# A change to a kernel

A Trainium2 kernel in Tile. Each change is traced through the code before it is run; then its result is given, and at the end why.

## The inputs

From the reference program:

~~~python
D_MODEL = 1024
BATCH = 1
SEQ = 1024
DEPTH = 1
CHUNK = 64
Q_BLOCK = 128
FOX_HEADS = 8
FOX_HEAD_DIM = 64
FOX_WIDTH = FOX_HEADS * FOX_HEAD_DIM
DIFF_HEADS = 4
DIFF_HEAD_DIM = 64
DIFF_V_DIM = 2 * DIFF_HEAD_DIM
DIFF_WIDTH = DIFF_HEADS * DIFF_V_DIM
N_BRANCH = 2
IN_COLS = 3 * FOX_WIDTH + FOX_HEADS + 3 * DIFF_WIDTH + N_BRANCH * D_MODEL
N_GROUPS = 4
EXPERTS_PER_GROUP = 8
N_EXPERTS = N_GROUPS * EXPERTS_PER_GROUP
TOP_K_EXPERT = 2
D_EXPERT = D_MODEL // 2
MOE_BLOCK = 128
EPS = 1e-6
kernel_name = "fox_diffattn_hiermoe_hybrid_block"
_drawn_inputs = setup_inputs
def setup_inputs(seed: int = 0) -> dict:
    key = jax.random.key(seed)
    ks = jax.random.split(key, 24)
    n = jax.random.normal
    f = jnp.float32
    L = DEPTH
    return {
        "x": n(ks[0], (BATCH, SEQ, D_MODEL), f),
        "g_mix": 1.0 + 0.01 * n(ks[1], (L, D_MODEL), f),
        "w_in": n(ks[2], (L, D_MODEL, IN_COLS), f) * D_MODEL ** -0.5,
        "b_fgate": 1.0 + 0.5 * n(ks[3], (L, FOX_HEADS), f),
        "b_gate": 0.1 * n(ks[4], (L, N_BRANCH * D_MODEL), f),
        "lam_q1": 0.1 * n(ks[5], (L, DIFF_HEAD_DIM), f),
        "lam_k1": 0.1 * n(ks[6], (L, DIFF_HEAD_DIM), f),
        "lam_q2": 0.1 * n(ks[7], (L, DIFF_HEAD_DIM), f),
        "lam_k2": 0.1 * n(ks[8], (L, DIFF_HEAD_DIM), f),
        "g_subln": 1.0 + 0.01 * n(ks[9], (L, DIFF_V_DIM), f),
        "w_pa": n(ks[10], (L, FOX_WIDTH, D_MODEL), f) * FOX_WIDTH ** -0.5,
        "w_pb": n(ks[11], (L, DIFF_WIDTH, D_MODEL), f) * DIFF_WIDTH ** -0.5,
        "w_o": n(ks[12], (L, D_MODEL, D_MODEL), f) * D_MODEL ** -0.5,
        "g_moe": 1.0 + 0.01 * n(ks[13], (L, D_MODEL), f),
        "w_group": n(ks[14], (L, D_MODEL, N_GROUPS), f) * D_MODEL ** -0.5,
        "b_group": 0.01 * n(ks[15], (L, N_GROUPS), f),
        "w_expert": n(ks[16], (L, D_MODEL, N_EXPERTS), f) * D_MODEL ** -0.5,
        "b_expert": 0.01 * n(ks[17], (L, N_GROUPS, EXPERTS_PER_GROUP), f),
        "w1": n(ks[18], (L, N_EXPERTS, D_MODEL, D_EXPERT), f) * D_MODEL ** -0.5,
        "w3": n(ks[19], (L, N_EXPERTS, D_MODEL, D_EXPERT), f) * D_MODEL ** -0.5,
        "w2": n(ks[20], (L, N_EXPERTS, D_EXPERT, D_MODEL), f) * D_EXPERT ** -0.5,
        "g_final": 1.0 + 0.01 * n(ks[21], (D_MODEL,), f),
    }
def setup_inputs(seed=0):
    import zlib
    import numpy as np
    out = dict(_drawn_inputs(seed))
    spreads = {}
    factors = {'g_mix': 2.918,
     'lam_q1': 8.0,
     'g_subln': 4.982,
     'g_moe': 2.984,
     'b_group': 8.0,
     'b_expert': 5.699,
     'g_final': 5.491}
    for name, (base, spread) in spreads.items():
        noise = np.random.default_rng([zlib.crc32(name.encode()), seed]).standard_normal(out[name].shape)
        drawn = base * np.exp(spread * noise) if base else spread * noise
        out[name] = __import__('jax').numpy.asarray(drawn.astype(out[name].dtype))
    for name, factor in factors.items():
        out[name] = (out[name] * factor).astype(out[name].dtype)
    return out
~~~

## The kernel

This version passes the check below. Parts that the changes do not touch are left out, as marked.

~~~python
import math
from contextlib import ExitStack
import concourse.bass as bass
import concourse.tile as tile
from concourse import mybir
from concourse._compat import with_exitstack
F32 = mybir.dt.float32
F32R = mybir.dt.float32r
BF16 = mybir.dt.bfloat16
I32 = mybir.dt.int32
AF = mybir.ActivationFunctionType
OP = mybir.AluOpType
AX = mybir.AxisListType
PSUM = bass.MemoryType.PSUM
S = 1024
D = 1024
NT = S // 128
KC = D // 128
FOX_H = 8
DIFF_H = 4
N_EXP = 32
N_GRP = 4
PER_GRP = 8
D_EXP = 512
EPS = 1e-6
NEG = -1e30
# ... lines 27 to 33 stand in the diff
def split(nc, hi, lo, src, scale=None):
    if scale is None:
        nc.scalar.activation(hi, src, AF.Copy)
        nc.vector.tensor_tensor(lo, src, f32(hi), op=OP.subtract)
    else:
        nc.scalar.activation(hi, src, AF.Copy, scale=scale)
        nc.vector.scalar_tensor_tensor(lo, src, scale, f32(hi), op0=OP.mult, op1=OP.subtract)
class Block:
    def __init__(self, ctx, tc, a):
        self.ctx, self.tc, self.nc, self.a = ctx, tc, tc.nc, a
        self.dbg = {}
    def pool(self, st, name, bufs=1, **kw):
        return st.enter_context(self.tc.tile_pool(name=name, bufs=bufs, reuse_waits="tile", **kw))
    def dram(self, name, shape, dt):
        return self.tc.dram_tile(shape, dt, name=name)
    def constants(self):
# ... lines 50 to 53 left out
        self.ident = c.tile([128, 128], F32, name="ident")
        nc.vector.tensor_scalar(self.ident, jp, 0.0, None, op0=OP.is_equal)
# ... lines 56 to 59 left out
        self.before = c.tile([128, 128], BF16, name="before")
        nc.vector.tensor_scalar(self.before, jp, 0.0, None, op0=OP.is_gt)
# ... lines 62 to 79 left out
        for i in range(2):
            nc.vector.scalar_tensor_tensor(lt[:, 2 * i], lt[:, 2 * i], 1.0, lt[:, 2 * i + 1],
                                           op0=OP.mult, op1=OP.mult, accum_out=ls[:, i:i + 1])
# ... lines 83 to 86 left out
    def bcast(self, ap, n=128):
        ap = ap if len(ap.shape) == 1 else ap.rearrange(
            " ".join("abcd"[:len(ap.shape)]) + " -> (" + " ".join("abcd"[:len(ap.shape)]) + ")")
        return bass.AP(tensor=ap.tensor, offset=ap.offset, ap=[[0, n], [1, ap.shape[0]]])
    def rstd(self, pool, ss, n, tag):
        nc = self.nc
        m = pool.tile([128, 1], F32, name=tag + "m")
        nc.vector.tensor_scalar(m, ss, 1.0 / n, EPS, op0=OP.mult, op1=OP.add)
        r = pool.tile([128, 1], F32, name=tag + "r")
        nc.gpsimd.tensor_tensor(r, m, self.mhalf[:, 0:1], op=OP.pow)
# ... lines 97 to 105 stand in the diff
        with ExitStack() as st:
            wp = self.pool(st, "wv", 2)
            xp = self.pool(st, "xs", 2)
            gp = self.pool(st, "gm", 1)
            pp = self.pool(st, "pz1", 2, space=PSUM)
            gm = gp.tile([128, D], F32, name="gm")
            W = {}
            def load_w(c):
                c0, w = ((C_FV, 256), (C_FV + 256, 264), (C_DV, 256), (C_DV + 256, 256))[c]
                raw = wp.tile([128, KC, 264], F32, name="wraw")
                hi = wp.tile([128, KC, 264], F32R, name="whi")
                lo = wp.tile([128, KC, 264], F32R, name="wlo")
                src = a["w_in"][0].rearrange("(c p) n -> p c n", p=128)
                for k in range(0, KC, 4):
                    nc.sync.dma_start(raw[:, k:k + 4, :w], src[:, k:k + 4, c0:c0 + w])
                    split(nc, hi[:, k:k + 4, :w], lo[:, k:k + 4, :w], raw[:, k:k + 4, :w])
                W[c] = hi, lo, w
            def norm(t):
                xt = xp.tile([128, D], F32, name="xt")
# ... lines 125 to 128 left out
                ss = xp.tile([128, 1], F32, name="ss")
# ... lines 130 to 133 left out
                    ps = pp.tile([128, 4, 128], F32, name="pt")
# ... lines 135 to 138 left out
            def values(c, t):
                hi, lo, w = W[c]
                ps = pp.tile([128, 264], F32, name="pv")
                tk = slice(t * 128, (t + 1) * 128)
# ... lines 143 to 146 left out
                nh, dv = (4, 64) if c < 2 else (2, 128)
                vs = xp.tile([128, 512], F32R, name="vs", bufs=3)
                v = vs.rearrange("p (h s d) -> p h s d", h=nh, s=2)
                src = ps[:, :256].rearrange("p (h d) -> p h d", h=nh)
# ... lines 151 to 167 left out
    def stage_forget(self):
        nc = self.nc
        self.fscr = self.dram("fscr", [FOX_H, S], F32)
        with ExitStack() as st:
            p = self.pool(st, "fg")
            pp = self.pool(st, "pfg", space=PSUM)
# ... lines 174 to 189 left out
            nc.vector.tensor_scalar(tri, ji, 0.0, None, op0=OP.is_ge)
            ps = pp.tile([64, S], F32, name="pf")
            for hb in range(2):
                js = [j for j in range(NT) if j * 128 < (hb + 1) * 512]
                for j in js:
                    k0 = max(hb * 512, j * 128)
                    nc.tensor.matmul(ps[:, k0:(hb + 1) * 512], st_[:, j], tri[:, k0 - j * 128:(hb + 1) * 512 - j * 128],
                                     start=(j == 0), stop=(j == js[-1]))
            t1 = p.tile([8, S], F32, name="t1")
            nc.scalar.activation(t1, ps[32:40], AF.Copy)
            nc.vector.scalar_tensor_tensor(t1, ps[0:8], -1.0, t1, op0=OP.mult, op1=OP.subtract)
            nc.sync.dma_start(self.fscr, t1)
    def z2_setup(self, st):
        self.qscr_f = self.dram("qscr_f", [FOX_H, 128, S], F32)
        self.kscr_f = self.dram("kscr_f", [FOX_H, 128, S], F32)
# ... lines 205 to 213 stand in the diff
        raw = self.wzp.tile([128, KC, 128], F32, name="zraw")
        hi = self.wzp.tile([128, KC, 128], F32R, name="zhi")
        lo = self.wzp.tile([128, KC, 128], F32R, name="zlo")
        nc.sync.dma_start(raw, src[:, :, c0:c0 + 128])
        nc.scalar.activation(hi, raw, AF.Copy)
        nc.gpsimd.tensor_tensor(lo, raw, f32(hi), op=OP.subtract)
        for hb in range(2):
            tk = slice(hb * 512, (hb + 1) * 512)
            ps = self.ppz.tile([128, 512], F32, name="pz")
            for k in range(KC):
                nc.tensor.matmul(ps, hi[:, k], self.hT[0][:, k, tk], start=(k == 0), stop=False)
                nc.tensor.matmul(ps, hi[:, k], self.hT[1][:, k, tk], start=False, stop=False)
                nc.tensor.matmul(ps, lo[:, k], self.hT[0][:, k, tk], start=False, stop=(k == KC - 1))
            sh = self.szp.tile([128, 512], F32, name="sh")
# ... lines 228 to 230 left out
            else:
                sl = self.szp.tile([128, 512], F32, name="sl")
# ... lines 233 to 240 left out
    def z2_gates(self):
        for j in range(16):
            self.z2_chunk(C_G + 128 * j, "g", self.gscr, j)
    def att_setup(self, st):
        nc = self.nc
        self.oscr = [self.dram(f"oscr{s}", [D, S], F32) for s in range(2)]
# ... lines 247 to 249 left out
        self.vp = self.pool(st, "v", 3)
        self.tp = self.pool(st, "te", 4)
        self.ptp = self.pool(st, "PT", 3)
        self.sp = self.pool(st, "small", 8)
# ... lines 254 to 260 stand in the diff
        n = (i + 1) * 128
        t = self.tp.tile([128, S], F32, name="te")
        nm = None
        for c0 in range(0, n, 512):
            w = min(512, max(256, n - c0))
            v = min(512, n - c0)
            ps = self.pps.tile([128, 512], F32, name="ps")
# ... lines 268 to 272 left out
            m = self.sp.tile([128, 1], F32, name="nm")
            nc.vector.tensor_tensor_reduce(out=t[:, c0:c0 + v], in0=ps[:, :v], in1=bias[:, c0:c0 + v], scale=-1.0,
                                           scalar=3.0e38 if nm is None else nm, op0=OP.add, op1=OP.min, accum_out=m)
# ... lines 276 to 289 left out
            ps = self.ppt.tile([128, 4, 128], F32, name="pt")
# ... lines 291 to 310 left out
    def store_o(self, row, m, hb, o32):
        nc = self.nc
        hi = self.op.tile([128, 512], F32R, name="ohi")
        lo = self.op.tile([128, 512], F32R, name="olo")
# ... lines 315 to 317 left out
    def fox_head(self, h):
# ... lines 319 to 322 left out
        V = None
        for hb in range(2):
            Q, Qx = self.load_q(self.qscr_f, h, hb)
            if V is None:
                V = self.vp.tile([128, NT, 128], F32R, name="v")
                nc.sync.dma_start(f32(V), self.vscr_f.rearrange("(b p) h d -> p b h d", p=128)[:, :, h])
            po = self.ppo.tile([128, 512], F32, name="po")
# ... lines 330 to 341 left out
            pr = self.ppt.tile([128, 512], F32, name="pt")
# ... lines 343 to 363 left out
    def diff_head(self, h):
# ... lines 365 to 368 left out
        V = None
        for hb in range(2):
            Q = [self.load_q(self.qscr_d, 2 * h + c, hb) for c in range(2)]
            if V is None:
                V = []
                for s in range(2):
                    V.append(self.vp.tile([128, NT, 128], F32R, name="v"))
                    nc.sync.dma_start(f32(V[s]), self.vscr_d.rearrange("(b p) h d -> p b h d", p=128)
                                      [:, :, h, s * 128:(s + 1) * 128])
            po = self.ppo.tile([128, 512], F32, name="po")
# ... lines 379 to 395 left out
            sq = self.op.tile([128, 512], F32, name="sq", bufs=1)
            nc.scalar.activation(sq, po, AF.Square)
            pr = self.ppt.tile([128, 512], F32, name="pt")
            for b in range(4):
                nc.tensor.matmul(pr[:, b:b + 1], sq[:, b * 128:(b + 1) * 128], self.ones1, start=True, stop=True)
            ms = self.sp.tile([128, 4], F32, name="ms")
            nc.vector.scalar_tensor_tensor(ms, pr[:, 0:4], 1.0 / 128, rsum, op0=OP.mult, op1=OP.add)
            rc = self.sp.tile([128, 4], F32, name="rc")
            nc.gpsimd.tensor_tensor(rc, ms, self.mhalf[:, 0:4], op=OP.pow)
            pr2 = self.ppt.tile([128, 512], F32, name="pt")
            self.row_bcast(pr2, rc, 128)
            rb = self.op.tile([128, 512], F32, name="rb", bufs=1)
            nc.scalar.activation(rb, pr2, AF.Copy)
# ... lines 409 to 508 stand in the diff
        nc.sync.dma_start(self.tbl.rearrange("(e s) c -> e (s c)", e=N_EXP), flat)
        nc.sync.dma_start(self.tbl_o.rearrange("(e s) c -> e (s c)", e=N_OVF), flat[:N_OVF])
        self.io32 = p.tile([128, 32], F32, name="io32")
        nc.gpsimd.iota(self.io32, pattern=[[1, 32]], base=0, channel_multiplier=0, allow_small_or_imprecise_dtypes=True)
        self.tok2 = p.tile([128, NT, 2], F32, name="tok2")
        nc.gpsimd.iota(self.tok2, pattern=[[128, NT], [S, 2]], base=0, channel_multiplier=1,
                       allow_small_or_imprecise_dtypes=True)
        self.pos = p.tile([128, NT, 2], F32, name="pos")
        self.eid = p.tile([128, NT, 2], F32, name="eid")
        self.rec = p.tile([128, NT, 2, 2], F32, name="rec")
        self.prev = p.tile([128, NT + 1, 32], BF16, name="prev")
# ... lines 520 to 525 stand in the diff
        nc.vector.reduce_max(mx, x, axis=AX.X)
        c = p.tile([128, 32], F32, name=tag + "c")
        nc.vector.tensor_scalar(c[:, :n], x, mx, -1000.0, op0=OP.is_equal, op1=OP.mult)
        nc.vector.tensor_add(c[:, :n], c[:, :n], self.io32[:, :n])
        mi = p.tile([128, 1], F32, name=tag + "i")
        nc.vector.tensor_reduce(mi, c[:, :n], axis=AX.X, op=OP.min)
        return mx, mi, c
    def route_tile(self, t, lg):
        nc, p = self.nc, self.rwork
        gl, el = lg[:, 0:4], lg[:, 4:36]
        gm, gi, gc = self.first_max(p, gl, 4, "g")
        ngm = p.tile([128, 1], F32, name="ngm")
        nc.vector.tensor_scalar(ngm, gm, -1.0, None, op0=OP.mult)
# ... lines 539 to 548 left out
        for k in range(2):
# ... lines 550 to 552 left out
            nc.vector.tensor_scalar(self.eid[:, t, k:k + 1], mi, 1000.0, None, op0=OP.add)
            v.append(mx)
            oh.append(o)
            if k == 0:
                x2 = p.tile([128, 32], F32, name="em2")
                nc.vector.scalar_tensor_tensor(x2, o, NEG, x, op0=OP.mult, op1=OP.add)
                x = x2
        nv = p.tile([128, 1], F32, name="nv")
        nc.vector.tensor_scalar(nv, v[0], -1.0, None, op0=OP.mult)
        e2 = p.tile([128, 1], F32, name="e2")
        nc.scalar.activation(e2, v[1], AF.Exp, bias=nv)
        den = p.tile([128, 1], F32, name="den")
        nc.vector.scalar_tensor_tensor(den, e2, 1.0, gs, op0=OP.add, op1=OP.mult)
        nc.vector.reciprocal(self.rec[:, t, 0, 1:2], den)
# ... lines 567 to 573 stand in the diff
        for k in range(2):
            j = p.tile([128, 32], F32, name="junk")
# ... lines 576 to 605 stand in the diff
        ps = pp.tile([128, 32], F32, name="psl")
        nc.tensor.matmul(ps, self.onesb, self.prev[:, NT], start=True, stop=True)
# ... lines 608 to 616 stand in the diff
            nc.vector.tensor_copy(nx[:, :s], inc[:, :s])
            nc.vector.tensor_add(nx[:, s:], inc[:, s:], inc[:, :32 - s])
# ... lines 619 to 625 stand in the diff
            nc.vector.tensor_scalar(j1, inc[0:1], float(b), None, op0=OP.is_le)
# ... lines 627 to 715 stand in the diff
                nc.tensor.matmul(ps, GT[1][:, k], hi[:, j, nn], start=False, stop=(k == 3))
            nc.scalar.activation(y[:, nn], ps, AF.Copy, scale=wt)
# ... lines 718 to 798 stand in the diff
        with ExitStack() as st:
            self.z2_setup(st)
            self.diff_bias()
# ... lines 802 to 805 left out
            for h in range(FOX_H):
                self.fox_head(h)
            self.z2_qk(C_DQ, C_DK, self.qscr_d, self.kscr_d)
# ... lines 809 to 821 stand in the diff
_INS = ['x', 'g_mix', 'w_in', 'b_fgate', 'b_gate', 'lam_q1', 'lam_k1', 'lam_q2', 'lam_k2', 'g_subln',
        'w_pa', 'w_pb', 'w_o', 'g_moe', 'w_group', 'b_group', 'w_expert', 'b_expert', 'w1', 'w3', 'w2', 'g_final']
def kernel(**inputs):
# ... lines 825 to 831 left out
    for name in _INS:
        v = _np.ascontiguousarray(inputs[name])
        arrays[f"in_{name}_dram"] = v
        args[name] = nc.dram_tensor(f"in_{name}_dram", v.shape, _mybir.dt.from_np(v.dtype), kind="ExternalInput").ap()
# ... lines 836 to 840 left out
~~~

## The check

Each version is built for the chip and then run in the instruction-level simulator with its race detector on. The run must end, and the outputs must be finite and agree with the reference within bounds. A version can fail by a data race, a semaphore race, a deadlock, NaN or inf, wrong values, a read of memory that it has not written, or a refusal by the build. The simulator fills memory that was never written with NaN and refuses most reads of bytes that still belong to an earlier tile. Tile gives a tile its slot at its first write; tiles of one tag take their slots in the order in which the code first writes them, while other ready work may be reordered; a deadlock over slots is found when the kernel is built.

## Change 1, to the kernel above

~~~diff
--- before.py
+++ after.py
@@ -27,7 +27,8 @@
 LAM_INIT = 0.8 - 0.6 * math.exp(0.0)
 C_FQ, C_FK, C_FV, C_FF = 0, 512, 1024, 1536
 C_DQ, C_DK, C_DV, C_G = 1544, 2056, 2568, 3080
-N_OVF = 15
+CAP = 96
+N_OVF = 21
 PAD_ID = 4096.0
 def f32(ap):
     return ap.bitcast(F32)
@@ -97,9 +98,6 @@
         return r
     def stage_z1(self):
         nc, a = self.nc, self.a
-        hp = self.hpool = ExitStack()
-        p = self.pool(hp, "ht", side="right")
-        self.hT = [p.tile([128, KC, S], F32R, name=f"ht{i}") for i in range(2)]
         self.vscr_f = self.dram("vscr_f", [S, FOX_H, 128], F32)
         self.vscr_d = self.dram("vscr_d", [S, DIFF_H, 256], F32)
         self.ffall = self.cst.tile([128, NT, FOX_H], F32, name="ffall")
@@ -205,9 +203,11 @@
         self.qscr_d = self.dram("qscr_d", [2 * DIFF_H, 128, S], F32)
         self.kscr_d = self.dram("kscr_d", [2 * DIFF_H, 128, S], F32)
         self.gscr = self.dram("gscr", [2 * D, S], F32)
-        self.wzp = self.pool(st, "wz", 2)
-        self.szp = self.pool(st, "sz", 2)
-        self.ppz = self.pool(st, "pz2", 1, space=PSUM)
+        p = self.pool(st, "ht", side="right")
+        self.hT = [p.tile([128, KC, S], F32R, name=f"ht{i}") for i in range(2)]
+        self.wzp = self.pool(st, "wz", 2, side="right")
+        self.szp = self.pool(st, "sz", 2, side="right")
+        self.ppz = self.pool(st, "pz2", 2, space=PSUM)
     def z2_chunk(self, c0, kind, scr, j):
         nc = self.nc
         src = self.a["w_in"][0].rearrange("(c p) n -> p c n", p=128)
@@ -254,7 +254,7 @@
         self.op = self.pool(st, "oo", 2)
         self.pps = self.pool(st, "ps", 3, space=PSUM)
         self.ppt = self.pool(st, "pt", 2, space=PSUM)
-        self.ppo = self.pool(st, "po", 2, space=PSUM)
+        self.ppo = self.pool(st, "po", 1, space=PSUM)
     def scores(self, Q, Qx, K, i, bias, mask):
         nc = self.nc
         qs = slice(i % 4 * 128, (i % 4 + 1) * 128)
@@ -409,100 +409,106 @@
             t = self.op.tile([128, 512], F32, name="ot", bufs=1)
             nc.vector.scalar_tensor_tensor(t, po, self.gsub, rb, op0=OP.mult, op1=OP.mult)
             self.store_o(512 + h * 128, 128, hb, t)
-    def stage_proj(self):
+    def proj_setup(self, sa, sb):
         nc, a = self.nc, self.a
         self.x2 = self.dram("x2", [S, D], F32)
         self.h2 = self.dram("h2", [S, D], F32)
-        with ExitStack() as st:
-            cp = self.pool(st, "pc", 1)
-            wp = self.pool(st, "wp", 2)
-            yp = self.pool(st, "yp", 1)
-            op = self.pool(st, "op", 1)
-            tp = self.pool(st, "tpp", 2)
-            xp = self.pool(st, "xp", 2)
-            pp = self.pool(st, "ppj", 2, space=PSUM)
-            gmoe = cp.tile([128, D], F32, name="gmoe")
-            nc.sync.dma_start(gmoe, self.bcast(a["g_moe"]))
-            wr = cp.tile([128, KC, N_GRP + N_EXP], F32, name="wr")
-            nc.sync.dma_start(wr[:, :, 0:N_GRP], a["w_group"][0].rearrange("(c p) n -> p c n", p=128))
-            nc.sync.dma_start(wr[:, :, N_GRP:], a["w_expert"][0].rearrange("(c p) n -> p c n", p=128))
-            br = cp.tile([128, N_GRP + N_EXP], F32, name="br")
-            nc.sync.dma_start(br[:, 0:N_GRP], self.bcast(a["b_group"]))
-            nc.sync.dma_start(br[:, N_GRP:], self.bcast(a["b_expert"]))
-            wo = [cp.tile([128, KC, D], F32R, name=f"wo{s}") for s in range(2)]
-            def load_wo(j):
-                raw = wp.tile([128, KC, 128], F32, name="praw")
-                n = slice(j * 128, (j + 1) * 128)
-                nc.sync.dma_start(raw, a["w_o"][0].rearrange("(c p) n -> p c n", p=128)[:, :, n])
-                split(nc, wo[0][:, :, n], wo[1][:, :, n], raw)
-            for hb in range(2):
-                tk = slice(hb * 512, (hb + 1) * 512)
-                O = [op.tile([128, KC, 512], F32R, name=f"o{s}") for s in range(2)]
-                for br_ in range(2):
-                    for s in range(2):
-                        nc.sync.dma_start(f32(O[s][:, 4 * br_:4 * br_ + 4]),
-                                          self.oscr[s].rearrange("(c p) t -> p c t", p=128)[:, 4 * br_:4 * br_ + 4, tk])
-                Y = [yp.tile([128, KC, 512], F32R, name=f"y{s}") for s in range(2)]
-                for j in range(KC):
-                    n = slice(j * 128, (j + 1) * 128)
-                    raw = wp.tile([128, KC, 128], F32, name="praw")
-                    hi = wp.tile([128, KC, 128], F32R, name="phi")
-                    lo = wp.tile([128, KC, 128], F32R, name="plo")
-                    nc.sync.dma_start(raw[:, 0:4], a["w_pa"][0].rearrange("(c p) n -> p c n", p=128)[:, :, n])
-                    nc.sync.dma_start(raw[:, 4:8], a["w_pb"][0].rearrange("(c p) n -> p c n", p=128)[:, :, n])
-                    split(nc, hi, lo, raw)
-                    g = tp.tile([128, 2, 512], F32, name="g")
-                    for b in range(2):
-                        nc.sync.dma_start(g[:, b], self.gscr[b * D + j * 128:b * D + (j + 1) * 128, tk])
-                    for b in range(2):
-                        ps = pp.tile([128, 512], F32, name="pab")
-                        for k in range(4 * b, 4 * b + 4):
-                            nc.tensor.matmul(ps, hi[:, k], O[0][:, k], start=(k == 4 * b), stop=False)
-                            nc.tensor.matmul(ps, hi[:, k], O[1][:, k], start=False, stop=False)
-                            nc.tensor.matmul(ps, lo[:, k], O[0][:, k], start=False, stop=(k == 4 * b + 3))
-                        nc.vector.tensor_mul(g[:, b], ps, g[:, b])
-                    nc.vector.tensor_add(g[:, 0], g[:, 0], g[:, 1])
-                    split(nc, Y[0][:, j], Y[1][:, j], g[:, 0])
-                    if hb == 0:
-                        load_wo(j)
-                for t in range(4 * hb, 4 * hb + 4):
-                    q = slice((t % 4) * 128, (t % 4 + 1) * 128)
-                    rows = slice(t * 128, (t + 1) * 128)
-                    xt = xp.tile([128, D], F32, name="x2t")
-                    nc.sync.dma_start(xt, a["x"][0, rows])
-                    for nh in range(2):
-                        n = slice(nh * 512, (nh + 1) * 512)
-                        ps = pp.tile([128, 512], F32, name="pyo")
-                        for k in range(KC):
-                            nc.tensor.matmul(ps, Y[0][:, k, q], wo[0][:, k, n], start=(k == 0), stop=False)
-                            nc.tensor.matmul(ps, Y[0][:, k, q], wo[1][:, k, n], start=False, stop=False)
-                            nc.tensor.matmul(ps, Y[1][:, k, q], wo[0][:, k, n], start=False, stop=(k == KC - 1))
-                        nc.vector.tensor_add(xt[:, n], ps, xt[:, n])
-                    nc.sync.dma_start(self.x2[rows], xt)
-                    h = xp.tile([128, D], F32, name="h2t")
-                    ss = xp.tile([128, 1], F32, name="ss2")
-                    nc.scalar.activation(h, xt, AF.Square, accum_out=ss)
-                    r = self.rstd(xp, ss, D, "r2")
-                    nc.vector.scalar_tensor_tensor(h, xt, r, gmoe, op0=OP.mult, op1=OP.mult)
-                    nc.sync.dma_start(self.h2[rows], h)
-                    hT = xp.tile([128, KC, 128], F32, name="h2T", bufs=1)
-                    for k in range(0, KC, 4):
-                        pt = pp.tile([128, 4, 128], F32, name="pht", bufs=2)
-                        for j in range(4):
-                            nc.tensor.transpose(pt[:, j], h[:, (k + j) * 128:(k + j + 1) * 128], self.ident)
-                        nc.scalar.activation(hT[:, k:k + 4], pt, AF.Copy)
-                    pl = pp.tile([128, N_GRP + N_EXP], F32, name="pl", bufs=1)
-                    for k in range(KC):
-                        nc.tensor.matmul(pl, hT[:, k], wr[:, k], start=(k == 0), stop=(k == KC - 1))
-                    lg = xp.tile([128, N_GRP + N_EXP], F32, name="lg")
-                    nc.vector.tensor_add(lg, pl, br)
-                    self.route_tile(t, lg)
+        self.opp = self.pool(sa, "op", 1)
+        self.wpp = self.pool(sa, "wp", 2)
+        self.tpp = self.pool(sa, "tpp", 2)
+        self.rpsum = self.pool(sb, "ppt", 1, space=PSUM)
+        self.ppj = self.pool(sb, "ppj", 2, space=PSUM)
+        wop = self.pool(sb, "wo", 1, side="right")
+        self.wo = [wop.tile([128, KC, D], F32R, name=f"wo{s}") for s in range(2)]
+        self.yp = self.pool(sb, "yp", 1, side="right")
+        self.rwork = self.pool(sb, "rw", 2, side="right")
+        cp = self.pool(sb, "pc", 1, side="right")
+        self.xpp = self.pool(sb, "xp", 2, side="right")
+        self.gmoe = cp.tile([128, D], F32, name="gmoe")
+        nc.sync.dma_start(self.gmoe, self.bcast(a["g_moe"]))
+        wr = self.wroute = cp.tile([128, KC, N_GRP + N_EXP], F32, name="wr")
+        nc.sync.dma_start(wr[:, :, 0:N_GRP], a["w_group"][0].rearrange("(c p) n -> p c n", p=128))
+        nc.sync.dma_start(wr[:, :, N_GRP:], a["w_expert"][0].rearrange("(c p) n -> p c n", p=128))
+        br = self.broute = cp.tile([128, N_GRP + N_EXP], F32, name="br")
+        nc.sync.dma_start(br[:, 0:N_GRP], self.bcast(a["b_group"]))
+        nc.sync.dma_start(br[:, N_GRP:], self.bcast(a["b_expert"]))
+    def load_wo(self, j):
+        nc = self.nc
+        raw = self.wpp.tile([128, KC, 128], F32, name="praw")
+        n = slice(j * 128, (j + 1) * 128)
+        nc.sync.dma_start(raw, self.a["w_o"][0].rearrange("(c p) n -> p c n", p=128)[:, :, n])
+        split(nc, self.wo[0][:, :, n], self.wo[1][:, :, n], raw)
+    def branches(self, hb):
+        nc, a = self.nc, self.a
+        tk = slice(hb * 512, (hb + 1) * 512)
+        O = [self.opp.tile([128, KC, 512], F32R, name=f"o{s}") for s in range(2)]
+        for br_ in range(2):
+            for s in range(2):
+                nc.sync.dma_start(f32(O[s][:, 4 * br_:4 * br_ + 4]),
+                                  self.oscr[s].rearrange("(c p) t -> p c t", p=128)[:, 4 * br_:4 * br_ + 4, tk])
+        Y = self.Y = [self.yp.tile([128, KC, 512], F32R, name=f"y{s}") for s in range(2)]
+        for j in range(KC):
+            n = slice(j * 128, (j + 1) * 128)
+            raw = self.wpp.tile([128, KC, 128], F32, name="praw")
+            hi = self.wpp.tile([128, KC, 128], F32R, name="phi")
+            lo = self.wpp.tile([128, KC, 128], F32R, name="plo")
+            nc.sync.dma_start(raw[:, 0:4], a["w_pa"][0].rearrange("(c p) n -> p c n", p=128)[:, :, n])
+            nc.sync.dma_start(raw[:, 4:8], a["w_pb"][0].rearrange("(c p) n -> p c n", p=128)[:, :, n])
+            split(nc, hi, lo, raw)
+            g = self.tpp.tile([128, 2, 512], F32, name="g")
+            for b in range(2):
+                nc.sync.dma_start(g[:, b], self.gscr[b * D + j * 128:b * D + (j + 1) * 128, tk])
+            for b in range(2):
+                ps = self.ppj.tile([128, 512], F32, name="pab")
+                for k in range(4 * b, 4 * b + 4):
+                    nc.tensor.matmul(ps, hi[:, k], O[0][:, k], start=(k == 4 * b), stop=False)
+                    nc.tensor.matmul(ps, hi[:, k], O[1][:, k], start=False, stop=False)
+                    nc.tensor.matmul(ps, lo[:, k], O[0][:, k], start=False, stop=(k == 4 * b + 3))
+                nc.vector.tensor_mul(g[:, b], ps, g[:, b])
+            nc.vector.tensor_add(g[:, 0], g[:, 0], g[:, 1])
+            split(nc, Y[0][:, j], Y[1][:, j], g[:, 0])
+            if hb == 0:
+                self.load_wo(j)
+    def out_proj(self, t):
+        nc, a = self.nc, self.a
+        Y, wo = self.Y, self.wo
+        q = slice((t % 4) * 128, (t % 4 + 1) * 128)
+        rows = slice(t * 128, (t + 1) * 128)
+        xt = self.xpp.tile([128, D], F32, name="x2t")
+        nc.sync.dma_start(xt, a["x"][0, rows])
+        for nh in range(2):
+            n = slice(nh * 512, (nh + 1) * 512)
+            ps = self.ppj.tile([128, 512], F32, name="pyo")
+            for k in range(KC):
+                nc.tensor.matmul(ps, Y[0][:, k, q], wo[0][:, k, n], start=(k == 0), stop=False)
+                nc.tensor.matmul(ps, Y[0][:, k, q], wo[1][:, k, n], start=False, stop=False)
+                nc.tensor.matmul(ps, Y[1][:, k, q], wo[0][:, k, n], start=False, stop=(k == KC - 1))
+            nc.vector.tensor_add(xt[:, n], ps, xt[:, n])
+        nc.sync.dma_start(self.x2[rows], xt)
+        h = self.xpp.tile([128, D], F32, name="h2t")
+        ss = self.xpp.tile([128, 1], F32, name="ss2")
+        nc.scalar.activation(h, xt, AF.Square, accum_out=ss)
+        r = self.rstd(self.xpp, ss, D, "r2")
+        nc.vector.scalar_tensor_tensor(h, xt, r, self.gmoe, op0=OP.mult, op1=OP.mult)
+        nc.sync.dma_start(self.h2[rows], h)
+        hT = self.xpp.tile([128, KC, 128], F32, name="h2T", bufs=1)
+        for k in range(0, KC, 4):
+            pt = self.ppj.tile([128, 4, 128], F32, name="pht")
+            for j in range(4):
+                nc.tensor.transpose(pt[:, j], h[:, (k + j) * 128:(k + j + 1) * 128], self.ident)
+            nc.scalar.activation(hT[:, k:k + 4], pt, AF.Copy)
+        pl = self.rpsum.tile([128, N_GRP + N_EXP], F32, name="pl")
+        for k in range(KC):
+            nc.tensor.matmul(pl, hT[:, k], self.wroute[:, k], start=(k == 0), stop=(k == KC - 1))
+        lg = self.xpp.tile([128, N_GRP + N_EXP], F32, name="lg")
+        nc.vector.tensor_add(lg, pl, self.broute)
+        self.route_tile(t, lg)
     def route_setup(self):
         nc = self.nc
         p = self.rp = self.pool(self.ctx, "route")
-        self.tbl = self.dram("tbl", [N_EXP * 128, 2], F32)
-        self.tbl_o = self.dram("tbl_o", [N_OVF * 128, 2], F32)
-        fill = p.tile([32, 128, 2], F32, name="fill")
+        self.tbl = self.dram("tbl", [N_EXP * CAP, 2], F32)
+        self.tbl_o = self.dram("tbl_o", [N_OVF * CAP, 2], F32)
+        fill = p.tile([32, CAP, 2], F32, name="fill")
         nc.vector.memset(fill[:, :, 0], PAD_ID)
         nc.vector.memset(fill[:, :, 1], 0.0)
         flat = fill.rearrange("p a b -> p (a b)")
@@ -520,6 +526,8 @@
         nc.vector.memset(self.prev[:, 0], 0.0)
         for k in range(2):
             nc.vector.tensor_copy(self.rec[:, :, k, 0], self.tok2[:, :, k])
+        self.gfin = p.tile([128, D], F32, name="gfin")
+        nc.sync.dma_start(self.gfin, self.bcast(self.a["g_final"]))
     def first_max(self, p, x, n, tag):
         nc = self.nc
         mx = p.tile([128, 1], F32, name=tag + "x")
@@ -567,7 +575,7 @@
         nc.vector.tensor_mul(self.rec[:, t, 1, 1:2], self.rec[:, t, 0, 1:2], e2)
         sel = p.tile([128, 32], BF16, name="sel")
         nc.vector.tensor_add(sel, oh[0], oh[1])
-        pp = self.rpsum.tile([128, 32], F32, name="pl")
+        pp = self.rpsum.tile([128, 32], F32, name="pp")
         nc.tensor.matmul(pp, self.before, sel, start=True, stop=False)
         nc.tensor.matmul(pp, self.onesb, self.prev[:, t], start=False, stop=True)
         nc.vector.tensor_add(self.prev[:, t + 1], self.prev[:, t], sel)
@@ -576,30 +584,30 @@
             nc.vector.scalar_tensor_tensor(j, pp, 1.0, oh[k], op0=OP.mult, op1=OP.mult,
                                            accum_out=self.pos[:, t, k:k + 1])
         sl = p.tile([128, 2], F32, name="sl")
-        nc.vector.scalar_tensor_tensor(sl, self.eid[:, t], 128.0, self.pos[:, t], op0=OP.mult, op1=OP.add)
+        nc.vector.scalar_tensor_tensor(sl, self.eid[:, t], float(CAP), self.pos[:, t], op0=OP.mult, op1=OP.add)
         ov = p.tile([128, 2], F32, name="ov")
-        nc.vector.tensor_scalar(ov, self.pos[:, t], 128.0, 1.0e6, op0=OP.is_ge, op1=OP.mult)
+        nc.vector.tensor_scalar(ov, self.pos[:, t], float(CAP), 1.0e6, op0=OP.is_ge, op1=OP.mult)
         si = p.tile([128, 2], I32, name="si")
         nc.vector.tensor_add(si, sl, ov)
         for k in range(2):
             nc.gpsimd.indirect_dma_start(out=self.tbl, out_offset=bass.IndirectOffsetOnAxis(ap=si[:, k:k + 1], axis=0),
                                          in_=self.rec[:, t, k], in_offset=None,
-                                         bounds_check=N_EXP * 128 - 1, oob_is_err=False)
+                                         bounds_check=N_EXP * CAP - 1, oob_is_err=False)
     def slots(self, p, pp, tbl, ne, tag):
         nc = self.nc
-        raw = p.tile([32, 128, 2], F32, name=tag + "raw")
+        raw = p.tile([32, CAP, 2], F32, name=tag + "raw")
         nc.sync.dma_start(raw[:ne].rearrange("p a b -> p (a b)"), tbl.rearrange("(e s) c -> e (s c)", e=ne))
         ps = pp.tile([128, 2, 32], F32, name="psl")
         for c in range(2):
-            nc.tensor.transpose(ps[:, c, :ne], raw[:ne, :, c], self.ident[:ne, :ne])
-        yi = p.tile([128, 32], I32, name=tag + "y")
-        nc.vector.tensor_copy(yi[:, :ne], ps[:, 0, :ne])
-        gi = p.tile([128, 32], I32, name=tag + "g")
-        fi = p.tile([128, 32], F32, name=tag + "f")
-        nc.vector.tensor_scalar(fi[:, :ne], ps[:, 0, :ne], float(S), -float(S), op0=OP.is_ge, op1=OP.mult)
-        nc.vector.tensor_add(gi[:, :ne], ps[:, 0, :ne], fi[:, :ne])
-        w = p.tile([128, 32], F32, name=tag + "w")
-        nc.vector.tensor_copy(w[:, :ne], ps[:, 1, :ne])
+            nc.tensor.transpose(ps[:CAP, c, :ne], raw[:ne, :, c], self.ident[:ne, :ne])
+        yi = p.tile([CAP, 32], I32, name=tag + "y")
+        nc.vector.tensor_copy(yi[:, :ne], ps[:CAP, 0, :ne])
+        gi = p.tile([CAP, 32], I32, name=tag + "g")
+        fi = p.tile([CAP, 32], F32, name=tag + "f")
+        nc.vector.tensor_scalar(fi[:, :ne], ps[:CAP, 0, :ne], float(S), -float(S), op0=OP.is_ge, op1=OP.mult)
+        nc.vector.tensor_add(gi[:, :ne], ps[:CAP, 0, :ne], fi[:, :ne])
+        w = p.tile([CAP, 32], F32, name=tag + "w")
+        nc.vector.tensor_copy(w[:, :ne], ps[:CAP, 1, :ne])
         return gi, yi, w
     def overflow_slots(self, p, pp):
         nc = self.nc
@@ -608,9 +616,9 @@
         cnt = p.tile([128, 32], F32, name="cnt")
         nc.vector.tensor_copy(cnt, ps)
         nb = p.tile([128, 32], F32, name="nb")
-        nc.vector.tensor_scalar(nb, cnt, 128.0, None, op0=OP.is_gt)
-        for m in range(2, 8):
-            nc.vector.scalar_tensor_tensor(nb, cnt, 128.0 * m, nb, op0=OP.is_gt, op1=OP.add)
+        nc.vector.tensor_scalar(nb, cnt, float(CAP), None, op0=OP.is_gt)
+        for m in range(2, (S - 1) // CAP + 1):
+            nc.vector.scalar_tensor_tensor(nb, cnt, float(CAP * m), nb, op0=OP.is_gt, op1=OP.add)
         inc = nb
         for s in (1, 2, 4, 8, 16):
             nx = p.tile([128, 32], F32, name=f"inc{s}")
@@ -619,7 +627,7 @@
             inc = nx
         ob = p.tile([128, 32], F32, name="ob")
         nc.vector.tensor_sub(ob, inc, nb)
-        bl = p.tile([1, 16], F32, name="bl")
+        bl = p.tile([1, N_OVF + 1], F32, name="bl")
         j = p.tile([128, 32], F32, name="oj")
         j1 = p.tile([1, 32], F32, name="oj1")
         for b in range(N_OVF):
@@ -627,89 +635,87 @@
             nc.vector.reduce_sum(bl[:, b:b + 1], j1, axis=AX.X)
         nc.vector.tensor_scalar(bl[:, :N_OVF], bl[:, :N_OVF], float(N_EXP - 1), None, op0=OP.min)
         nc.vector.tensor_copy(bl[:, N_OVF:], inc[0:1, 31:32])
-        self.blk = p.tile([1, 16], I32, name="blk")
+        self.blk = p.tile([1, N_OVF + 1], I32, name="blk")
         nc.vector.tensor_copy(self.blk, bl)
         oo = p.tile([128, NT, 2], F32, name="oo_")
         for t in range(NT):
             for k in range(2):
                 nc.vector.scalar_tensor_tensor(j, self.io32, self.eid[:, t, k:k + 1], ob, op0=OP.is_equal, op1=OP.mult,
                                                accum_out=oo[:, t, k:k + 1])
-        nc.vector.scalar_tensor_tensor(oo, oo, 128.0, self.pos, op0=OP.mult, op1=OP.add)
+        nc.vector.scalar_tensor_tensor(oo, oo, float(CAP), self.pos, op0=OP.mult, op1=OP.add)
         big = p.tile([128, NT, 2], F32, name="big")
-        nc.vector.tensor_scalar(big, self.pos, 128.0, 1.0e6, op0=OP.is_lt, op1=OP.mult)
+        nc.vector.tensor_scalar(big, self.pos, float(CAP), 1.0e6, op0=OP.is_lt, op1=OP.mult)
         nc.vector.tensor_add(oo, oo, big)
         oi = p.tile([128, NT, 2], I32, name="oi")
-        nc.vector.tensor_scalar(oi, oo, -128.0, None, op0=OP.add)
+        nc.vector.tensor_scalar(oi, oo, -float(CAP), None, op0=OP.add)
+        return oi
+    def overflow_scatter(self, oi):
+        nc = self.nc
         for t in range(NT):
             for k in range(2):
                 nc.gpsimd.indirect_dma_start(
                     out=self.tbl_o, out_offset=bass.IndirectOffsetOnAxis(ap=oi[:, t, k:k + 1], axis=0),
-                    in_=self.rec[:, t, k], in_offset=None, bounds_check=N_OVF * 128 - 1, oob_is_err=False)
-    def expert_weights(self, e):
-        nc, a = self.nc, self.a
-        out = []
-        for wi, n in enumerate(("w1", "w3", "w2")):
-            src = a[n][0, e].rearrange("(c p) n -> p c n", p=128)
-            for s in range(2):
-                shape = [128, 4, D_EXP] if wi < 2 else [128, 2, D]
-                kc = shape[1]
-                raw = self.wr.tile(shape, F32, name="mraw")
-                nc.sync.dma_start(raw, src[:, s * kc:(s + 1) * kc])
-                hi = self.wh.tile(shape, F32R, name="mhi")
-                lo = self.wh.tile(shape, F32R, name="mlo")
-                out.append((raw, hi, lo))
-        return out
-    def expert_split(self, w, i):
-        nc = self.nc
-        raw, hi, lo = w[i]
+                    in_=self.rec[:, t, k], in_offset=None, bounds_check=N_OVF * CAP - 1, oob_is_err=False)
+    def expert_piece(self, e, i):
+        wi, s = divmod(i, 2)
+        shape = [128, 4, D_EXP] if wi < 2 else [128, 2, D]
+        raw = self.wr.tile([128, 2 * D], F32, name="mraw").rearrange("p (k n) -> p k n", k=shape[1])
+        src = self.a[("w1", "w3", "w2")[wi]][0, e].rearrange("(c p) n -> p c n", p=128)
+        self.nc.sync.dma_start(raw, src[:, s * shape[1]:(s + 1) * shape[1]])
+        return raw, shape
+    def expert_split(self, raw, shape, i):
+        nc = self.nc
+        hi = self.wh.tile(shape, F32R, name="mhi")
+        lo = self.wh.tile(shape, F32R, name="mlo")
         nc.scalar.activation(hi, raw, AF.Copy)
         if i % 3 == 2:
             nc.gpsimd.tensor_tensor(lo, raw, f32(hi), op=OP.subtract)
         else:
             nc.vector.tensor_tensor(lo, raw, f32(hi), op=OP.subtract)
+        return hi, lo
     def expert_gather(self, X, gi):
         self.nc.gpsimd.indirect_dma_start(out=X, out_offset=None, in_=self.h2,
                                           in_offset=bass.IndirectOffsetOnAxis(ap=gi, axis=0),
                                           bounds_check=S - 1, oob_is_err=False)
     def expert_x(self, X):
         nc = self.nc
-        XT = [self.xp.tile([128, KC, 128], F32R, name=f"XT{s}") for s in range(2)]
+        XT = [self.xp.tile([128, KC, CAP], F32R, name=f"XT{s}") for s in range(2)]
         for k in range(0, KC, 4):
-            pt = self.pt.tile([128, 4, 128], F32, name="mpt")
+            pt = self.pt.tile([128, 4, CAP], F32, name="mpt")
             for j in range(4):
-                nc.tensor.transpose(pt[:, j], X[:, (k + j) * 128:(k + j + 1) * 128], self.ident)
+                nc.tensor.transpose(pt[:, j], X[:, (k + j) * 128:(k + j + 1) * 128], self.ident[:CAP, :CAP])
             split(nc, XT[0][:, k:k + 4], XT[1][:, k:k + 4], pt)
         return XT
     def expert_up(self, XT, w):
         nc = self.nc
         ab = []
         for m in range(2):
-            ps = self.pab.tile([128, D_EXP], F32, name=f"m{m}")
+            ps = self.pab.tile([CAP, D_EXP], F32, name=f"m{m}")
             for s in range(2):
-                _, hi, lo = w[2 * m + s]
+                hi, lo = w[2 * m + s]
                 for j in range(4):
                     k = 4 * s + j
                     nc.tensor.matmul(ps, XT[0][:, k], hi[:, j], start=(k == 0), stop=False)
                     nc.tensor.matmul(ps, XT[0][:, k], lo[:, j], start=False, stop=False)
                     nc.tensor.matmul(ps, XT[1][:, k], hi[:, j], start=False, stop=(k == KC - 1))
             ab.append(ps)
-        g = self.xp.tile([128, D_EXP], F32, name="mg")
+        g = self.xp.tile([CAP, D_EXP], F32, name="mg")
         nc.scalar.activation(g, ab[0], AF.Silu)
         nc.vector.tensor_mul(g, ab[1], g)
         return g
     def expert_down(self, g, w, wt, yi):
         nc = self.nc
-        GT = [self.xp.tile([128, 4, 128], F32R, name=f"GT{s}") for s in range(2)]
-        pt = self.pt.tile([128, 4, 128], F32, name="mpt")
+        GT = [self.xp.tile([128, 4, CAP], F32R, name=f"GT{s}") for s in range(2)]
+        pt = self.pt.tile([128, 4, CAP], F32, name="mpt")
         for j in range(4):
-            nc.tensor.transpose(pt[:, j], g[:, j * 128:(j + 1) * 128], self.ident)
+            nc.tensor.transpose(pt[:, j], g[:, j * 128:(j + 1) * 128], self.ident[:CAP, :CAP])
         split(nc, GT[0], GT[1], pt)
-        y = self.xp.tile([128, D], F32, name="my")
+        y = self.xp.tile([CAP, D], F32, name="my")
         for n in range(2):
-            ps = self.py.tile([128, 512], F32, name="mpy")
+            ps = self.py.tile([CAP, 512], F32, name="mpy")
             nn = slice(n * 512, (n + 1) * 512)
             for k in range(4):
-                _, hi, lo = w[4 + k // 2]
+                hi, lo = w[4 + k // 2]
                 j = k % 2
                 nc.tensor.matmul(ps, GT[0][:, k], hi[:, j, nn], start=(k == 0), stop=False)
                 nc.tensor.matmul(ps, GT[0][:, k], lo[:, j, nn], start=False, stop=False)
@@ -718,81 +724,92 @@
         nc.gpsimd.indirect_dma_start(out=self.ys, out_offset=bass.IndirectOffsetOnAxis(ap=yi, axis=0),
                                      in_=y, in_offset=None, bounds_check=2 * S - 1, oob_is_err=False)
     def moe_pools(self, st, deep):
-        self.wr = self.pool(st, "mwr", 8 if deep else 2)
         self.wh = self.pool(st, "mwh", 5 if deep else 6)
         self.xp = self.pool(st, "mx", 2 if deep else 1)
         self.pt = self.pool(st, "mpt", 2, space=PSUM)
         self.pab = self.pool(st, "mpab", 1, space=PSUM)
         self.py = self.pool(st, "mpy", 2, space=PSUM)
-    def stage_moe(self):
-        nc, tc, a = self.nc, self.tc, self.a
+    def moe_prefetch(self, st):
+        self.wr = self.pool(st, "mwr", 8)
+        self.pieces = {(e, i): self.expert_piece(e, i) for e, i in [(0, i) for i in range(6)] + [(1, 0), (1, 1)]}
+    def stage_moe(self, st):
+        nc, a = self.nc, self.a
         self.ys = self.dram("ys", [2 * S, D], F32)
         XB = 3
-        sp = self.pool(self.ctx, "moe")
-        X = [sp.tile([128, D], F32, name=f"X{i}") for i in range(XB)]
+        p = self.pool(st, "moe")
+        X = [p.tile([CAP, D], F32, name=f"X{i}") for i in range(XB)]
         for i in range(XB):
             nc.gpsimd.memset(X[i], 0.0)
-        with ExitStack() as st:
-            psl = self.pool(st, "psl", 1, space=PSUM)
-            self.moe_pools(st, True)
-            gi, yi, wt = self.slots(sp, psl, self.tbl, N_EXP, "s")
-            W, XT, G = {}, {}, {}
-            W[0] = self.expert_weights(0)
-            for e in range(XB - 1):
-                self.expert_gather(X[e], gi[:, e:e + 1])
-            for e in range(N_EXP):
-                if e + 1 < N_EXP:
-                    W[e + 1] = self.expert_weights(e + 1)
-                XT = self.expert_x(X[e % XB])
-                if e + XB - 1 < N_EXP:
-                    n = e + XB - 1
-                    self.expert_gather(X[n % XB], gi[:, n:n + 1])
+        psl = self.pool(st, "psl", 1, space=PSUM)
+        self.moe_pools(st, True)
+        gi, yi, wt = self.slots(p, psl, self.tbl, N_EXP, "s")
+        for e in range(XB - 1):
+            self.expert_gather(X[e], gi[:, e:e + 1])
+        for e in range(N_EXP):
+            if e + 1 < N_EXP:
                 for i in range(6):
-                    self.expert_split(W[e], i)
-                g = self.expert_up(XT, W[e])
-                self.expert_down(g, W[e], wt[:, e:e + 1], yi[:, e:e + 1])
-            self.overflow_slots(sp, psl)
-        with ExitStack() as st:
+                    if (e + 1, i) not in self.pieces:
+                        self.pieces[e + 1, i] = self.expert_piece(e + 1, i)
+            XT = self.expert_x(X[e % XB])
+            if e + XB - 1 < N_EXP:
+                n = e + XB - 1
+                self.expert_gather(X[n % XB], gi[:, n:n + 1])
+            w = [self.expert_split(*self.pieces.pop((e, i)), i) for i in range(6)]
+            g = self.expert_up(XT, w)
+            self.expert_down(g, w, wt[:, e:e + 1], yi[:, e:e + 1])
+        self.oslots = self.overflow_slots(self.rp, psl)
+        self.final(lambda: self.wr.tile([128, 2 * D], F32, name="mraw"))
+    def overflow(self):
+        nc, tc = self.nc, self.tc
+        n = nc.values_load(self.blk[0:1, N_OVF:N_OVF + 1], min_val=0, max_val=N_OVF)
+        with tc.If(n > 0), ExitStack() as st:
+            self.overflow_scatter(self.oslots)
+            self.wr = self.pool(st, "owr", 2)
             self.moe_pools(st, False)
-            n = nc.values_load(self.blk[0:1, N_OVF:N_OVF + 1], min_val=0, max_val=N_OVF)
+            X = self.xp.tile([CAP, D], F32, name="oX")
             with tc.For_i(0, n) as i:
-                rec = self.xp.tile([128, 2], F32, name="orec")
-                nc.sync.dma_start(rec, self.tbl_o[bass.ds(i * 128, 128)])
-                gy = self.xp.tile([128, 2], I32, name="ogy")
-                fi = self.xp.tile([128, 1], F32, name="ofi")
+                nc.gpsimd.memset(X, 0.0)
+                rec = self.xp.tile([CAP, 2], F32, name="orec")
+                nc.sync.dma_start(rec, self.tbl_o[bass.ds(i * CAP, CAP)])
+                gy = self.xp.tile([CAP, 2], I32, name="ogy")
+                fi = self.xp.tile([CAP, 1], F32, name="ofi")
                 nc.vector.tensor_scalar(fi, rec[:, 0:1], float(S), -float(S), op0=OP.is_ge, op1=OP.mult)
                 nc.vector.tensor_add(gy[:, 0:1], rec[:, 0:1], fi)
                 nc.vector.tensor_copy(gy[:, 1:2], rec[:, 0:1])
-                self.expert_gather(X[0], gy[:, 0:1])
+                self.expert_gather(X, gy[:, 0:1])
                 e = nc.values_load(self.blk[0:1, bass.ds(i, 1)], engines=[mybir.EngineType.SP],
                                    min_val=0, max_val=N_EXP - 1)
-                w = self.expert_weights(e)
-                XT = self.expert_x(X[0])
-                for j in range(6):
-                    self.expert_split(w, j)
+                w = [self.expert_split(*self.expert_piece(e, j), j) for j in range(6)]
+                XT = self.expert_x(X)
                 g = self.expert_up(XT, w)
                 self.expert_down(g, w, rec[:, 1:2], gy[:, 1:2])
-    def stage_final(self):
+            p = self.pool(st, "ofin", 2)
+            self.final(lambda: p.tile([128, 2 * D], F32, name="ofin"))
+    def final(self, tile):
         nc, a = self.nc, self.a
-        with ExitStack() as st:
-            p = self.pool(st, "fin", 3)
-            gp = self.pool(st, "fing", 1)
-            gf = gp.tile([128, D], F32, name="gf")
-            nc.sync.dma_start(gf, self.bcast(a["g_final"]))
-            for t in range(NT):
-                rows = slice(t * 128, (t + 1) * 128)
-                xt = p.tile([128, D], F32, name="fx")
-                nc.sync.dma_start(xt, self.x2[rows])
-                y = [p.tile([128, D], F32, name=f"fy{k}") for k in range(2)]
-                for k in range(2):
-                    nc.sync.dma_start(y[k], self.ys[k * S + t * 128:k * S + (t + 1) * 128])
-                nc.vector.tensor_add(y[0], y[0], y[1])
-                nc.vector.tensor_add(xt, xt, y[0])
-                ss = p.tile([128, 1], F32, name="ssf")
-                nc.scalar.activation(y[1], xt, AF.Square, accum_out=ss)
-                r = self.rstd(p, ss, D, "rf")
-                nc.vector.scalar_tensor_tensor(y[0], xt, r, gf, op0=OP.mult, op1=OP.mult)
-                nc.sync.dma_start(a["out"][0, rows], y[0])
+        gf = self.gfin
+        X2 = []
+        for t in range(0, NT, 2):
+            x = tile()
+            nc.sync.dma_start(x.rearrange("p (t d) -> p t d", t=2),
+                              self.x2[t * 128:(t + 2) * 128].rearrange("(t p) d -> p t d", p=128))
+            X2 += [x[:, :D], x[:, D:]]
+            if len(X2) == 4:
+                self.final_tiles(X2, t - 2, tile)
+                X2 = []
+    def final_tiles(self, X2, t0, tile):
+        nc, a = self.nc, self.a
+        for j, xt in enumerate(X2):
+            t = t0 + j
+            y = tile().rearrange("p (k d) -> p k d", k=2)
+            nc.sync.dma_start(y, self.ys.rearrange("(k t) d -> t k d", k=2)[t * 128:(t + 1) * 128])
+            nc.vector.tensor_add(xt, xt, y[:, 0])
+            nc.vector.tensor_add(xt, xt, y[:, 1])
+            ss = self.rp.tile([128, 1], F32, name="ssf", bufs=2)
+            nc.scalar.activation(y[:, 0], xt, AF.Square, accum_out=ss)
+            r = self.rstd(self.rp, ss, D, "rf")
+            nc.vector.scalar_tensor_tensor(y[:, 1], xt, r, self.gfin, op0=OP.mult, op1=OP.mult)
+            nc.sync.dma_start(a["out"][0, t * 128:(t + 1) * 128], y[:, 1])
     def run(self):
         self.constants()
         self.route_setup()
@@ -809,13 +826,19 @@
             for h in range(DIFF_H):
                 self.diff_head(h)
             self.z2_gates()
-            self.hpool.close()
-        with ExitStack() as st:
-            self.rwork = self.pool(st, "rw", 2)
-            self.rpsum = self.pool(st, "rps", 1, space=PSUM)
-            self.stage_proj()
-        self.stage_moe()
-        self.stage_final()
+        with ExitStack() as sm:
+            with ExitStack() as sb:
+                with ExitStack() as sa:
+                    self.proj_setup(sa, sb)
+                    self.branches(0)
+                    for t in range(4):
+                        self.out_proj(t)
+                    self.branches(1)
+                self.moe_prefetch(sm)
+                for t in range(4, 8):
+                    self.out_proj(t)
+            self.stage_moe(sm)
+        self.overflow()
 @with_exitstack
 def hybrid_block_kernel(ctx: ExitStack, tc: tile.TileContext, **a):
     Block(ctx, tc, a).run()
~~~

### Trace

**Step 1. Hunks in order.**
- Constants: `CAP = 96`, `N_OVF` goes from 15 to 21.
- `stage_z1`: `hT` and the pool `ht` move to `z2_setup`. There `wz` and `sz` move to the right side, and PSUM `pz2` goes from 1 to 2 buffers.
- `att_setup`: `po` goes from 2 to 1 buffer.
- `stage_proj` is split into `proj_setup`, `load_wo`, `branches` and `out_proj`, with pools on two stacks `sa` and `sb`.
- `route_setup`: tables are sized by `CAP`, and `gfin` (4 KiB) is added. `route_tile`: PSUM tag `pp`, constants by `CAP`.
- `slots` and `overflow_slots`: 96-row tiles; the scatter becomes its own method.
- Experts: `expert_piece` gives one `mraw` tile per piece; 96-row tiles throughout.
- `moe_prefetch`, `stage_moe`, `overflow` (under `tc.If`), `final` and `final_tiles` replace the old stages. `run` has new stacks.

**Step 2. Is `hT` named before its first use?**
`run` opens `self.z2_setup(st)` right after `route_setup`. The call to `stage_z1` is not printed; no printed line precedes `z2_setup` with it, so it belongs to lines 802 to 805, after the two tiles are made. Those lines are left out and nothing more is claimed about them.

**Step 3. PSUM banks.**
- Attention: `pz` 2 + `ps` 3 + `pt` 2 + `po` 1 = 8 banks.
- Projection: `pl` 1 + `pp` 1 in `rpsum`; `pab`, `pyo`, `pht` two each = 6; total 8.
- MoE: `psl` 1, `mpt` 2, `m0` and `m1` 1 each, `mpy` 2; total 7. Tile `[128, 4, 96]` F32 is 1536 bytes, inside one 2 KiB bank.

The Trainium skill's PSUM page gives 8 banks of 2 KiB, so all three fit.

One `po` buffer: the printed code makes a single `po` per `hb`. The next one waits only for reads written earlier in the code. Some of those reads are unprinted.

**Step 4. SBUF and the order of pools.**
Left, in `sa`: `o0`, `o1` 32 KiB; three `wp` tags of 4 KiB times 2 = 24; `g` 8; total 64 KiB. `moe_prefetch` opens after `sa` closes: 8 × 8 KiB = 64 KiB, the same span. Right, in `sb`: `wo` 64, `y` 32, `pc` about 5, `xp` about 20, `rw` small. The whole projection set is what the old stage held, plus `gfin` and, now in `self.rp`, the small tiles of `overflow_slots` and `final_tiles`. MoE: `mwr` 64, `mwh` 5 × 16 = 80, X 12, `mx` 2 × 15 = 30, so 186 KiB against 192 before. The base pools are partly unprinted, so no full total can be formed. `sb` closes while `mwr` is open, but its SBUF pools are on the right side, so the left stack is not popped out of order.

**Step 5. Capacity arithmetic.**
Slot = 96·eid + pos. `pos >= 96` adds 1e6, so the bounds check of 32·96 − 1 drops it. There are 2048 assignments; an overflow block needs at least 96 assignments ahead of it in its expert, so there are at most 21 blocks. `range(2, 1023 // 96 + 1)` gives m = 2..10, and the last threshold is 960 < 1024. `bl` has 22 columns, and column 21 holds the count. These agree.

Transposes: `raw[:ne, :, c]` is [32, 96] in and `ps[:96]` out. Each slice of `X` is [96, 128] with `ident[:96, :96]`. The shapes match.

**Step 6. Raw weight slots in the main loop.**
Prefetch takes 8 tiles: (0,0..5), (1,0), (1,1). Trip e=0 asks for (1,2)..(1,5); their DMAs wait for the slots of (0,0)..(0,3). Those are released by `expert_split`, which needs only loaded data and `mhi`/`mlo` slots. Five splits have slots; the sixth waits for `expert_up` on piece 0, whose operands `XT`, hi and lo come from earlier instructions. No load issued later is needed, so this proceeds. A middle trip e=15 brings six pieces while six are held: 12 against 8, with the same release path. At e=31 nothing is fetched and six are popped.

**Step 7. `final` after the main loop, on `mraw`.**
x(t=0) and x(t=2) take two slots, then `y = tile()` takes a third. With 8 buffers, up to six more are free. `y[:, 0]` is overwritten by Square after being added, and `y[:, 1]` is written after both adds. `ys` viewed as `"(k t) d -> t k d"` gives rows t and S+t. This closes on the buffer count.

**Step 8. Does the same `final` fit inside `overflow`?**
The pool is `p = self.pool(st, "ofin", 2)`, and every request is `p.tile([128, 2 * D], F32, name="ofin")`: one tag, two slots. By hand:
- t=0: `x = tile()`, DMA from `x2`; slot 0. `X2` has 2 entries.
- t=2: `x = tile()`, DMA; slot 1. `X2` has 4 entries, so `final_tiles(X2, 0, tile)` runs.
- j=0: `y = tile()`, first written by the DMA from `ys`. It needs a third slot.

Who frees a slot? Slot 0 holds the tile of which `X2[0]` and `X2[1]` are halves. A release depends on all accessors of the tile, among them `nc.vector.tensor_add(xt, xt, y[:, 0])` at j=0, which reads the very y that has no slot. Slot 1 is used at j=2 and j=3, which need y tiles later in the same tag.

Could reordering help? Tiles of one tag are first written in code order, so y(j=0) must come before the others, and its consumer is needed for slot 0's release. The cycle is: DMA into y0 → release of x0 → `tensor_add` at j=0 → DMA into y0. Only a third buffer would break it, and 2 is what the line gives.

**Step 9. Is that path skipped when n is 0?**
`with tc.If(n > 0), ExitStack() as st:` is a run-time branch. The Python body is traced and its slots are assigned at build whatever the counts. The cycle therefore does not depend on the data.

**Step 10. The rest of `overflow`.**
Two raw slots are enough for the loop: each piece is split at once, and 6 `mwh` buffers serve 6 pieces. `oX` is cleared on each trip before the gather. The gather follows in the code and writes the same tile, so Tile orders the pair. `self.oslots` lives in `self.rp`, held by `self.ctx`, and is written by `overflow_slots` before the branch. Nothing fails earlier here.

**Step 11. Weighing.**
The `ofin` cycle is certain on every schedule and is met when the build assigns slots. The competing risk is a space refusal from `gfin` added to unprinted pools in attention; no printed line shows it. The forecast is a deadlock over slots of the tag `ofin`, found while the kernel is built.

Verdict before the run: it deadlocks (chance of passing: 4 in 100).

### Result

The version deadlocked.

~~~text
DeadlockException: Deadlock detected!
Tile ofin_14916 (needed by I-14917, InstDMACopy from kernel.py::805) is waiting for a slot of tag 'ofin' (without tag= or offset=, a tile's tag is its name) of pool 'ofin' (bufs=2); all of that tag's slots are held by ofin_14912, ofin_14914.
If the tiles on a line above must be live at the same time, raise bufs= for their tag or give some of them another tag.
  line 860, in kernel: with _tile.TileContext(nc) as tc:
~~~

## Trying a fix

Step 8 found this cycle: ofin_14912 and ofin_14914 are the x tiles of t=0 and t=2, and ofin_14916 is the first y, waiting under bufs=2. The repair must supply a third slot, for y, while both x tiles live.

~~~diff
--- before.py
+++ after.py
@@ -784,5 +784,5 @@
                 g = self.expert_up(XT, w)
                 self.expert_down(g, w, rec[:, 1:2], gy[:, 1:2])
-            p = self.pool(st, "ofin", 2)
+            p = self.pool(st, "ofin", 3)
             self.final(lambda: p.tile([128, 2 * D], F32, name="ofin"))
     def final(self, tile):
~~~

With three slots, each y can load, finish its output store and release its slot to the next y; both x tiles free theirs before the next pair. The cost is 8 KiB more per partition: raw weights 16, split weights 96, ofin 24 and small tiles near 20, about 156 KiB against 186 in the main loop. The remaining risk is an ordering fault between the two final passes, or another fault in the branch, hidden by the deadlock. Chance of passing: 83 in 100.

The patched version passed the check.

The pass confirms that a third slot ends the deadlock; it does not show whether the check's inputs entered `tc.If(n > 0)`, and the patched version was not run on a chip. The patch cures the fault for the check. It gives up 8 KiB per partition inside the branch and no part of the change. The other caller of `final` draws on eight `mraw` buffers, so it needs no mending.

## Why change 1 failed

Tile frees a slot only when all accessors of its holder are done, as step 8 states, and the check's text fixes the order of first writes within a tag. Before the change, `stage_final` gave x and y separate tags, `fx`, `fy0` and `fy1`, in a pool of three buffers, so a live x tile never held a slot that y needed.

On a chip. The build stops while the instructions are being ordered, so no program exists and nothing reaches a chip.

The trace in hindsight. The forecast was right, by the true cause. Step 8 decided it, and step 9 rightly held that the branch does not hide the cycle from the build.

Step 8 says "Only a third buffer would break it"; a tag of its own for y would break it too, as the message's last line allows. One count in step 7 is off by one: after two x tiles and the first y tile, five of the eight `mraw` slots are free, not six, since the six include that y. Its conclusion stands. Step 1 is wrong to give `overflow_slots` 96-row tiles and the experts "96-row tiles throughout": `cnt`, `nb`, the raw and split weights, and the `XT` and `GT` tiles have 128 rows, and in the last two 96 is the column count. The forecast does not rest on it. The thresholds m = 2..10, 21 blocks, 8, 8 and 7 banks, and 186 against 192 KiB hold on recounting.

Step 2 rested on left-out lines for the call of `stage_z1`, and steps 3 and 4 on unprinted `po` reads and base pools. The patched version differs only in the buffer count, and it needs more space in the branch. Its pass settles the doubts over space, pool order and `po` for the check.

To carry over. When one helper draws all its tiles through a passed-in allocator, count the tiles live together under that tag for each caller's own `bufs`, including a caller inside a run-time branch, because its slots are assigned at build time all the same.
